# A change to a kernel

A Trainium2 kernel in raw Bass. Each change is traced through the code before it is run; then its result is given, and at the end why.

## The inputs

From the reference program:

~~~python
D_MODEL = 1024
BATCH = 1
SEQ = 1024
DEPTH = 2
DEC_BATCH = 8
DEC_SEQ = 16
PAST_LEN = 128
CHUNK = 64
N_A_LAYERS = DEPTH // 2
N_B_LAYERS = DEPTH - N_A_LAYERS
RET_HEADS = 4
RET_DK = D_MODEL // RET_HEADS
RET_DV = 2 * RET_DK
RET_QK_W = RET_HEADS * RET_DK
RET_VW = RET_HEADS * RET_DV
RET_IN = 2 * RET_QK_W + 2 * RET_VW
ROPE_BASE = 10000.0
FOX_HEADS = 8
FOX_KV_HEADS = 4
FOX_GROUP = FOX_HEADS // FOX_KV_HEADS
FOX_DH = 128
FOX_W = FOX_HEADS * FOX_DH
FOX_IN = 2 * FOX_W
KV_W = FOX_KV_HEADS * FOX_DH
KV_OUT = 2 * KV_W + FOX_HEADS
Q_BLOCK = 128
EPS = 1e-6
kernel_name = 'yoco_retention_fox_streaming_step'
F32 = jnp.float32
_drawn_inputs = setup_inputs
def setup_inputs(seed: int = 0) -> dict:
    key = jax.random.key(seed)
    ks = jax.random.split(key, 32)
    D = D_MODEL
    nrm = jax.random.normal
    s_d = D ** -0.5
    return {
        'x_prompt': nrm(ks[0], (BATCH, SEQ, D), F32),
        'x_sample': nrm(ks[1], (DEC_BATCH, DEC_SEQ, D), F32),
        'state_ret': 0.05 * nrm(ks[2], (N_A_LAYERS, DEC_BATCH, RET_HEADS, RET_DK, RET_DV), F32),
        'cache_k': nrm(ks[3], (DEC_BATCH, PAST_LEN, FOX_KV_HEADS, FOX_DH), F32),
        'cache_v': nrm(ks[4], (DEC_BATCH, PAST_LEN, FOX_KV_HEADS, FOX_DH), F32),
        'cache_logf': jax.nn.log_sigmoid(2.0 + nrm(ks[5], (DEC_BATCH, PAST_LEN, FOX_HEADS), F32)),
        'c_prompt': nrm(ks[6], (BATCH, D), F32),
        'c_sample': nrm(ks[7], (DEC_BATCH, D), F32),
        'a_norm_g': 1.0 + 0.02 * nrm(ks[8], (N_A_LAYERS, D), F32),
        'a_ada_w': 0.5 * s_d * nrm(ks[9], (N_A_LAYERS, D, 3 * D), F32),
        'a_ada_b': 0.02 * nrm(ks[10], (N_A_LAYERS, 3 * D), F32),
        'a_w_in': s_d * nrm(ks[11], (N_A_LAYERS, D, RET_IN), F32),
        'a_gn_g': 1.0 + 0.02 * nrm(ks[12], (N_A_LAYERS, RET_VW), F32),
        'a_w_out': (RET_VW ** -0.5) * nrm(ks[13], (N_A_LAYERS, RET_VW, D), F32),
        'kv_norm_g': 1.0 + 0.02 * nrm(ks[14], (D,), F32),
        'kv_ada_w': 0.5 * s_d * nrm(ks[15], (D, 2 * D), F32),
        'kv_ada_b': 0.02 * nrm(ks[16], (2 * D,), F32),
        'kv_w': s_d * nrm(ks[17], (D, KV_OUT), F32),
        'kv_fb': 2.0 + 0.1 * nrm(ks[18], (FOX_HEADS,), F32),
        'k_norm_g': 1.0 + 0.02 * nrm(ks[19], (FOX_DH,), F32),
        'b_norm_g': 1.0 + 0.02 * nrm(ks[20], (N_B_LAYERS, D), F32),
        'b_ada_w': 0.5 * s_d * nrm(ks[21], (N_B_LAYERS, D, 3 * D), F32),
        'b_ada_b': 0.02 * nrm(ks[22], (N_B_LAYERS, 3 * D), F32),
        'b_w_in': s_d * nrm(ks[23], (N_B_LAYERS, D, FOX_IN), F32),
        'b_q_norm_g': 1.0 + 0.02 * nrm(ks[24], (N_B_LAYERS, FOX_DH), F32),
        'b_w_out': (FOX_W ** -0.5) * nrm(ks[25], (N_B_LAYERS, FOX_W, D), F32),
    }
def setup_inputs(seed=0):
    import zlib
    import numpy as np
    out = dict(_drawn_inputs(seed))
    spreads = {}
    factors = {'cache_logf': 6.835,
     'a_gn_g': 8.0,
     'kv_norm_g': 2.98,
     'k_norm_g': 2.89,
     'b_norm_g': 8.0,
     'b_ada_b': 7.695,
     'b_q_norm_g': 8.0}
    for name, (base, spread) in spreads.items():
        noise = np.random.default_rng([zlib.crc32(name.encode()), seed]).standard_normal(out[name].shape)
        drawn = base * np.exp(spread * noise) if base else spread * noise
        out[name] = __import__('jax').numpy.asarray(drawn.astype(out[name].dtype))
    for name, factor in factors.items():
        out[name] = (out[name] * factor).astype(out[name].dtype)
    return out
~~~

## The kernel

This version passes the check below. Parts that the changes do not touch are left out, as marked.

~~~python
from contextlib import ExitStack, contextmanager
import numpy as np
import concourse.bass as bass
from concourse import mybir
F32 = mybir.dt.float32
F32R = mybir.dt.float32r
ALU = mybir.AluOpType
ACT = mybir.ActivationFunctionType
AX = mybir.AxisListType
P = 128
D = 1024
SEQ = 1024
DEC_BATCH, DEC_SEQ, PAST = 8, 16, 128
TOKENS = SEQ + DEC_BATCH * DEC_SEQ
TILES = TOKENS // P
PT = SEQ // P
RH, DK, DV = 4, 256, 512
VW = RH * DV
FH, KVH, DH = 8, 4, 128
KT = D // P
CW = 512
SUBS = 4
KS = KT // SUBS
NB3 = 384
EPS = 1e-6
NEG = -1.0e30
ROPE_BASE = 10000.0
BR = 32
def tables():
    f = np.float32
    pos = np.concatenate([np.arange(SEQ), PAST + np.tile(np.arange(DEC_SEQ), DEC_BATCH)]).astype(f)
    half = DK // 2
    inv = np.power(f(ROPE_BASE), -np.arange(half, dtype=f) / f(half)).astype(f)
    ang = (inv[:, None] * pos[None, :]).astype(f)
    lg = np.log1p(-np.exp2(-5.0 - np.arange(RH, dtype=np.float64)))
    i = np.arange(P)
    ks = DK ** -0.5
    diff = i[None, :] - i[:, None]
    same = (i[None, :] // DEC_SEQ) == (i[:, None] // DEC_SEQ)
    intra = np.stack([np.where(diff >= 0, np.exp(np.maximum(diff, 0) * g), 0) * ks for g in lg], 1)
    intra_s = np.stack([np.where((diff >= 0) & same, np.exp(np.maximum(diff, 0) * g), 0) * ks for g in lg], 1)
    ones = np.ones((P, 1, 1))
    qdec = ones * np.stack([np.exp((i + 1.0) * g) for g in lg], 0)[None]
    loc = i % DEC_SEQ
# ... lines 45 to 51 stand in the diff
    for j in range(4):
        sel_gate[BR * j + DEC_BATCH, 0, j, :] = 1
        for b in range(DEC_BATCH):
            sel_gate[BR * j + b, 1, j, b * DEC_SEQ:(b + 1) * DEC_SEQ] = 1
    sel_bias = np.zeros((4, 4, BR))
    for j in range(4):
        sel_bias[j, j] = 1
    mask = np.where(i[None, :] <= i[:, None], 0, NEG)
    sel_head = np.zeros((FH, FH, P))
    for h in range(FH):
        sel_head[h, h] = 1
    row_j, row_g, row_q = i // 32, (i // DEC_SEQ) % 2, i % DEC_SEQ
    sel_group = np.zeros((FH, KVH, P))
    for kv in range(KVH):
        sel_group[2 * kv + row_g, kv, i] = 1
    mask_s, own_s = np.zeros((P, 2, P)), np.zeros((P, 2, P))
    for r in range(2):
        b = 4 * r + row_j
        ok = (i[None, :] // DEC_SEQ == b[:, None]) & (loc[None, :] <= row_q[:, None])
        mask_s[:, r] = np.where(ok, 0, NEG)
        own_s[:, r] = i[None, :] == (b * DEC_SEQ + row_q)[:, None]
    t = dict(ident=np.eye(P), cos=np.cos(ang), sin=np.sin(ang), intra=intra, intra_s=intra_s,
             qdec=qdec, qdec_s=qdec_s, kdec=kdec, kdec_s=kdec_s, cdec=cdec, cdec_s=cdec_s,
             sel_gate=sel_gate, sel_bias=sel_bias, mask=mask, sel_head=sel_head, sel_group=sel_group,
             mask_s=mask_s, own_s=own_s)
    return {k: np.ascontiguousarray(v.reshape(v.shape[0], -1), dtype=f) for k, v in t.items()}
class Program:
    def __init__(self, nc, ctx, dram, table):
# ... lines 80 to 91 left out
        self.cT = self.sb("cT", [P, KT, BR])
        self.mod_a = [self.sb(f"mod_a{m}", [P, KT, DEC_BATCH + 1]) for m in range(3)]
        self.mod_b = [self.sb(f"mod_b{m}", [P, KT, DEC_BATCH + 1]) for m in range(3)]
    def sb(self, name, shape, dt=F32):
        return self.ctx.enter_context(self.nc.sbuf_tensor(name, shape, dt))
    def sem(self, name):
        return self.ctx.enter_context(self.nc.semaphore(name))
# ... lines 99 to 101 left out
    for n, sem in enumerate(sems):
# ... lines 103 to 106 left out
    def sem(name):
        taken.append(nc.alloc_semaphore(prefix + name))
        return taken[-1]
# ... lines 110 to 113 left out
    def __init__(self, eng, sem, start=0):
        self.eng, self.sem, self.n, self.base = eng, sem, start, 0
# ... lines 116 to 127 left out
def columns(w, row0, c0):
    def pieces(raw, r):
        return [(raw[:, k], w[bass.ds(r + row0 + k * P, P), c0:c0 + CW]) for k in range(KS)]
    return pieces
def head_columns(w, h):
    def pieces(raw, r):
        rows = w[bass.ds(r, KS * P), :].rearrange("(k p) c -> p k c", p=P)
        return [(raw[:, :, 0:DK], rows[:, :, h * DK:(h + 1) * DK]), (raw[:, :, DK:2 * DK], rows[:, :, D + h * DK:D + (h + 1) * DK])]
# ... lines 136 to 143 left out
def modulation(pr, dve, m, t):
    t = t.rearrange("p (c j b) -> p j c b", c=4, j=4)
    for jj in range(2):
        dve.tensor_copy(pr.mod_b[m][:, 4 * jj:4 * jj + 4, :], t[:, jj, :, 0:DEC_BATCH + 1])
    for jj in range(2):
        for c in range(4):
            ins = dve.tensor_scalar(pr.mod_a[m][:, 4 * jj + c, :], t[:, 2 + jj, c, 0:DEC_BATCH + 1], 1.0, pr.norm_g[:, m, 4 * jj + c:4 * jj + c + 1], ALU.add, ALU.mult)
    return ins
def condition(pr, x, x_rows, weight):
# ... lines 153 to 155 left out
    with ExitStack() as ctx:
        sb = lambda n, s, dt=F32: ctx.enter_context(nc.sbuf_tensor(n, s, dt))
        ps = lambda n, s: ctx.enter_context(nc.psum_tensor(n, s, F32))
        sem = ctx.enter_context(semaphores(nc, "ada_"))
        c_rows = sb("c_rows", [BR, D])
        c_silu = sb("c_silu", [BR, D])
        w = sb("ada_w_sb", [P, 4, 4, CW])
        bias = sb("ada_bias", [P, CW])
        rows = sb("ada_rows", [P, CW])
# ... lines 165 to 177 left out
        def _(sp):
            sp.wait_ge(c_ready, 1)
            sp.dma_start(c_rows[0:DEC_BATCH], dr["c_sample"]).then_inc(in_landed, 16)
            sp.dma_start(c_rows[DEC_BATCH:DEC_BATCH + 1], dr["c_prompt"]).then_inc(in_landed, 16)
# ... lines 182 to 192 left out
        def _(pool):
# ... lines 194 to 196 left out
            for j in range(4):
                pool.dma_start(bias[BR * j:BR * j + 9, :], dr["a_ada_b"][0:1, j * CW:(j + 1) * CW].to_broadcast([9, CW])).then_inc(b_landed, 16)
# ... lines 199 to 217 left out
        def _(pe):
            pe.wait_ge(s_silu, 1)
            for k in range(KT):
                ins = pe.transpose(ps_c[:, k * BR:(k + 1) * BR], c_silu[:, k * P:(k + 1) * P], pr.ident[0:BR, 0:BR])
            ins.then_inc(c_turned, 1)
            pe.wait_ge(cT_ready, 1)
            for k in range(KT):
                pe.wait_ge(w_landed[k % 4], 16 * (k // 4 + 1))
                for j in range(4):
                    ins = pe.matmul(ps_ada[BR * j:BR * (j + 1), :], pr.cT[:, k, :], w[:, k % 4, j, :],
                                    start=k == 0, stop=k == KT - 1, tile_position=(0, BR * j), skip_group_check=True)
                ins.then_inc(w_read, 1)
            pe.wait_ge(rows_ready, 1)
            for c in range(4):
                ins = pe.transpose(ps_t[:, c * P:(c + 1) * P], rows[:, c * P:(c + 1) * P], pr.ident[:, :])
            ins.then_inc(turned, 1)
        @block.vector
        def _(dve):
            dve.sem_inc(pr.raw_split, 2)
            dve.wait_ge(c_turned, 1)
            dve.tensor_copy(pr.cT[:, :, :], ps_c[:, 0:KT * BR]).then_inc(cT_ready, 1)
# ... lines 239 to 242 left out
            dve.tensor_tensor(rows[:, :], ps_ada[:, :], bias[:, :], ALU.add).then_inc(rows_ready, 1)
# ... lines 244 to 248 left out
            dve.tensor_scalar(stat[:, 1, :], stat[:, 0, :], 1.0 / D, EPS, ALU.mult, ALU.add).then_inc(me_done, 1)
            dve.wait_ge(rt_done, 1)
            dve.reciprocal(pr.rstd[:, :], stat[:, 2, :])
def project(pr, name, source, norm, mod, groups, chunk0, after, forget=False, gate_layer=None, residual=None, gain=None, sums=False, rows_here=None, side=False):
    nc, dr = pr.nc, pr.dram
    with ExitStack() as ctx:
        sb = lambda n, s, dt=F32: ctx.enter_context(nc.sbuf_tensor(f"{name}_{n}", s, dt))
        ps = lambda n, s: ctx.enter_context(nc.psum_tensor(f"{name}_{n}", s, F32))
        sem = ctx.enter_context(semaphores(nc, f"{name}_"))
# ... lines 258 to 298 left out
        if side:
# ... lines 300 to 302 left out
            sel_bias = part_of_x(4 * BR)[0:4].rearrange("p (j b) -> p j b", j=4)
            side_c = part_of_x(4 * BR).rearrange("p (s e b) -> p s e b", s=2, e=2)
# ... lines 305 to 368 left out
        def _(sp):
# ... lines 370 to 391 left out
            if side:
                side_load(0)
                sp.dma_start(sel_bias[:, :, :], pr.table["sel_bias"].rearrange("p (j b) -> p j b", j=4)).then_inc(side_tab, 16)
                for m, rows in (("a", slice(0, 2)), ("b", slice(2, 4))):
                    sp.dma_start(side_bias[rows, 0, :], dr[f"{m}_ada_b"][0:1, 4 * CW:6 * CW].rearrange("o (j c) -> (o j) c", c=CW)).then_inc(side_tab, 16)
# ... lines 397 to 405 left out
        def _(pool):
            if norm:
                for d in range(KT):
# ... lines 409 to 412 left out
                    pool.tensor_tensor(xs[:, d % 2].rearrange("p (t c) -> p t c", t=TILES), xv[:, :, d * P:(d + 1) * P],
                                       pr.rstd[:, :].rearrange("p (t o) -> p t o", o=1).to_broadcast([P, TILES, P]), ALU.mult).then_inc(xs_ready, 1)
# ... lines 415 to 463 left out
        def _(act):
# ... lines 465 to 482 left out
            for g in groups:
                def body(i, s, stop, head, g=g):
# ... lines 485 to 493 left out
                    if side:
                        if not (isinstance(i, int) and g is groups[0]):
                            act.wait_ge(side_used, 2 * c - 2)
                        act.copy(side_c[:, s, :, :], pr.cT[:, bass.ds(4 * i + 2 * s, 2), :]).then_inc(side_c_ready, 1)
# ... lines 498 to 531 left out
        def _(pe):
# ... lines 533 to 575 left out
            def side_start(r):
# ... lines 577 to 582 left out
                for j in range(4):
                    pe.matmul(ps_side[r][BR * j:BR * (j + 1), :], sel_bias[:, j, :], side_bias[:, r, :],
                              start=True, stop=True, tile_position=(0, BR * j), skip_group_check=True)
            def side_steps(r, c, s):
                pe.wait_ge(side_c_ready, c + 1)
                for e in range(2):
                    pe.wait_ge(side_landed[e], 32 * c + 32)
                    for j in range(4):
                        ins = pe.matmul(ps_side[r][BR * j:BR * (j + 1), :], side_c[:, s, e, :], side_w[e][:, j, :],
                                        start=False, stop=True, tile_position=(0, BR * j), skip_group_check=True)
# ... lines 593 to 627 left out
        def _(dve):
# ... lines 629 to 635 left out
            def modulated(d):
# ... lines 637 to 640 left out
                if mod is None:
                    dve.tensor_scalar(z.rearrange("p (a c) -> p a c", a=3), src[:, :, 0:NB3], gain[:, d:d + 1], None, ALU.mult).then_inc(ht_ready, 1)
                    return
                A, B = pr.mod_a[mod], pr.mod_b[mod]
                smp = z[:, SEQ:TOKENS].rearrange("p (b s) -> p b s", b=DEC_BATCH)
                per = [m[:, d, 0:DEC_BATCH].rearrange("p (b o) -> p b o", o=1).to_broadcast([P, DEC_BATCH, DEC_SEQ]) for m in (A, B)]
                dve.tensor_tensor(smp, src[:, 2, SEQ - 2 * NB3:NB3].rearrange("p (b s) -> p b s", b=DEC_BATCH), per[0], ALU.mult).then_inc(dve_own, 1)
                dve.tensor_scalar(z[:, 0:2 * NB3].rearrange("p (a c) -> p a c", a=2), src[:, 0:2, 0:NB3], A[:, d, DEC_BATCH:], B[:, d, DEC_BATCH:], ALU.mult, ALU.add)
                dve.tensor_scalar(z[:, 2 * NB3:SEQ], src[:, 2, 0:SEQ - 2 * NB3], A[:, d, DEC_BATCH:], B[:, d, DEC_BATCH:], ALU.mult, ALU.add)
                dve.wait_ge(dve_own, d + 1)
                dve.tensor_tensor(smp, smp, per[1], ALU.add).then_inc(ht_ready, 1)
# ... lines 652 to 671 left out
            def forget_gates():
# ... lines 673 to 675 left out
                fc.link(dve.tensor_scalar(f_sb[:, :], f_sb[:, :], f_bias[:, 0:1], None, ALU.add))
                fc.link(dve.tensor_scalar(f_abs[:, :], f_sb[:, :], -1.0, None, ALU.mult))
# ... lines 678 to 684 left out
            for g in groups:
# ... lines 686 to 688 left out
                def body(i, s, stop, head, g=g, k=k, per_chunk=per_chunk, start=start, nn=norm_no):
# ... lines 690 to 701 left out
                    for t in range(g["tiles"]):
# ... lines 703 to 705 left out
                        if k == "rotary" and t % 2:
# ... lines 707 to 713 left out
                            chain.link(dve.tensor_tensor(a, x1, co, ALU.mult))
                            chain.link(dve.tensor_tensor(b, x2, si, ALU.mult))
                            chain.link(dve.tensor_tensor(ost[:, (t - 1) % 4, 0:NB3], a, b, ALU.subtract))
                            chain.link(dve.tensor_tensor(a, x2, co, ALU.mult))
                            chain.link(dve.tensor_tensor(b, x1, si, ALU.mult))
                            dve.sem_inc(stage_read, 1)
                            chain.link(dve.tensor_tensor(ost[:, t % 4, 0:NB3], a, b, ALU.add))
                            dve.sem_inc(posted, 1)
                        elif k == "norm":
# ... lines 723 to 726 left out
                            chain.link(dve.tensor_tensor(tmp[:, 0, :], stage[:, slot, :], stage[:, slot, :], ALU.mult))
                            chain.link(dve.tensor_reduce(small[:, 0, 0, :], tmp[:, 0, :].rearrange("p (h c) -> p h c", h=4), AX.X, ALU.add))
                            n = g["post0"] + (2 * i + s) * TILES + t
                            dve.tensor_scalar(small[:, 0, 1, :], small[:, 0, 0, :], 1.0 / DH, EPS, ALU.mult, ALU.add).then_inc(root_in, 1)
# ... lines 731 to 735 left out
                            chain.link(dve.tensor_tensor(t4, st, r, ALU.mult))
                            dve.sem_inc(stage_read, 1)
                            if g["scale"] != 1.0:
                                chain.link(dve.scalar_tensor_tensor(os, t4, g["scale"], gb, ALU.mult, ALU.mult))
                            else:
                                chain.link(dve.tensor_tensor(os, t4, gb, ALU.mult))
                            dve.sem_inc(posted, 1)
                        elif k == "residual":
# ... lines 744 to 749 left out
                            chain.link(dve.tensor_tensor(tmp[:, t % 2, :], stage[:, slot, :], gate[:, int(t == PT), col:col + CW], ALU.mult))
                            dve.sem_inc(stage_read, 1)
                            dve.wait_ge(rin_landed[t % 3], 16 * (3 * (2 * i + s) + t // 3 + 1))
                            dve.tensor_tensor(ost[:, slot, :], tmp[:, t % 2, :], rin[:, t % 3], ALU.add).then_inc(posted, 1)
# ... lines 754 to 771 left out
                            modulation(pr, dve, m, ps_t[:, 2, :]).then_inc(side_mod, 1)
                chain.n = start + 2 * g["pairs"] * per_chunk
                chain.base = 0
            if sums:
                dve.wait_ge(sq_done, 2 * TILES)
                chain.link(dve.tensor_tensor(stat[:, 0, :], half_sums[:, 0:TILES], half_sums[:, TILES:2 * TILES], ALU.add))
                dve.tensor_scalar(stat[:, 1, :], stat[:, 0, :], 1.0 / D, EPS, ALU.mult, ALU.add).then_inc(me_done, 1)
                dve.wait_ge(rt_done, 1)
                dve.reciprocal(pr.rstd[:, :], stat[:, 2, :])
def retention(pr):
    nc, dr = pr.nc, pr.dram
    NH2 = DK // P
    with ExitStack() as ctx:
        sb = lambda n, s, dt=F32: ctx.enter_context(nc.sbuf_tensor(f"ret_{n}", s, dt))
        ps = lambda n, s: ctx.enter_context(nc.psum_tensor(f"ret_{n}", s, F32))
        sem = ctx.enter_context(semaphores(nc, "ret_"))
        qT = sb("qT", [P, NH2, TOKENS])
        kT = sb("kT", [P, NH2, TOKENS])
        v = sb("v", [P, TILES, DV])
# ... lines 791 to 797 stand in the diff
        k_str = sb("k_str", [P, 2, DK])
        q_dec = sb("q_dec", [P, 2, NH2, P])
        state = sb("state", [P, 2, NH2, DV])
        r_in = sb("r_in", [P, 2, 4, NH2, DV])
        normed = sb("normed", [P, 2, DV])
        ost = sb("ost", [P, 2, DV])
        st6 = sb("st6", [P, 2, 6])
        mv = sb("mv", [P, 2, 2])
        sc = sb("sc", [P, 2, 4])
        ps_s = ps("ps_s", [P, 2, 512])
        ps_o = ps("ps_o", [P, 2, 512])
        ps_u = ps("ps_u", [P, 2, 2, 512])
        FIRST = 2
        q0_in, v0_in = sem("q0_in"), sem("v0_in")
        tabs, q_in, v_in, vs_in, g_in = sem("tabs"), sem("q_in"), sem("v_in"), sem("vs_in"), sem("g_in")
        r_landed = [sem(f"r_landed{i}") for i in range(2)]
        r_stored = [sem(f"r_stored{i}") for i in range(2)]
        ost_stored = [sem(f"ost_stored{i}") for i in range(2)]
# ... lines 816 to 824 stand in the diff
            portions = (slice(0, FIRST), slice(FIRST, TILES))
            def load_qk(h, part):
                c, landed = slice(portions[part].start * P, portions[part].stop * P), (q0_in, q_in)[part]
                sp.dma_start(kT[:, :, c], dr["qkT"][bass.ds(h * 4 + 2, 2), :, c].rearrange("a p t -> p a t")).then_inc(landed, 16)
                sp.dma_start(qT[:, :, c], dr["qkT"][bass.ds(h * 4, 2), :, c].rearrange("a p t -> p a t")).then_inc(landed, 16)
            def load_v(h, part):
                a, b = portions[part].start, min(portions[part].stop, PT)
                sp.dma_start(v[:, a:b, :], dr["v"][a * P:b * P, bass.ds(h * DV, DV)].rearrange("(t p) c -> p t c", p=P)).then_inc((v0_in, v_in)[part], 16)
# ... lines 833 to 839 stand in the diff
                    for j in range(4):
                        sp.dma_start(r_in[:, par, j], dr["state_ret"][2 * j + par, bass.ds(h, 1)].rearrange("o (a p) c -> p (o a) c", p=P)).then_inc(r_landed[par], 16)
            load_qk(0, 0)
            load_v(0, 0)
            sp.dma_start(intra[:, 0], pr.table["intra"]).then_inc(tabs, 16)
            sp.dma_start(intra[:, 1], pr.table["intra_s"]).then_inc(tabs, 16)
            sp.dma_start(qdec[:, :, 0], pr.table["qdec"]).then_inc(tabs, 16)
            sp.dma_start(qdec[:, :, 1:3], pr.table["qdec_s"]).then_inc(tabs, 16)
            with nc.allow_non_contiguous_dma(reason="small tables, once"):
                sp.dma_start(kdec[:, :, 0:1], pr.table["kdec"]).then_inc(tabs, 16)
                sp.dma_start(kdec[:, :, 1:], pr.table["kdec_s"]).then_inc(tabs, 16)
            sp.dma_start(cdec[:, 0], pr.table["cdec"]).then_inc(tabs, 16)
            sp.dma_start(cdec[:, 1], pr.table["cdec_s"]).then_inc(tabs, 16)
            load_qk(0, 1)
            load_v(0, 1)
            load_rest(0)
            with sp.Fori(1, RH) as h:
                sp.wait_ge(scored, h * TILES + 1)
                sp.wait_ge(q_ready, h * TILES + 1)
                for part in range(2):
                    load_qk(h, part)
                sp.wait_ge(o_done, h * TILES + 1)
                for part in range(2):
                    load_v(h, part)
                load_rest(h)
        @block.tensor
        def _(pe):
            pe.sem_inc(o_done, 1)
            pe.sem_inc(upd, 1)
            pe.sem_inc(scored, 1)
            with pe.Fori(0, RH) as h:
                def scores(c):
                    pe.wait_ge(decayed, h * TILES + max(c, 1) + 1)
                    if c in (0, FIRST):
                        pe.wait_ge(q_in if c else q0_in, h * 32 + 32)
                    for a in range(NH2):
                        pe.matmul(ps_s[:, c % 2, 0:P], kT[:, a, c * P:(c + 1) * P], qT[:, a, c * P:(c + 1) * P], start=a == 0, stop=a == NH2 - 1)
                    for a in range(NH2):
                        ins = pe.transpose(ps_s[:, c % 2, P + a * P:P + (a + 1) * P], kT[:, a, c * P:(c + 1) * P], pr.ident[:, :])
                    ins.then_inc(scored, 1)
                def output(c):
                    o = ps_o[:, c % 2, :]
                    pe.wait_ge(n_done, h * TILES + max(c, 1) + 1)
                    pe.wait_ge(decayed, h * TILES + c + 3)
                    ins = pe.matmul(o, s_in[:, c % 2, :], v[:, c, :], start=True, stop=c == 0)
                    if c:
                        pe.wait_ge(q_ready, h * TILES + c + 2)
                        pe.wait_ge(state_new, h * U + c + 1)
                        for a in range(NH2):
                            ins = pe.matmul(o, q_dec[:, c % 2, a, :], state[:, (c - 1) % 2, a, :], start=False, stop=a == NH2 - 1)
                    ins.then_inc(o_done, 1)
                def update(n, keys):
                    pe.wait_ge(state_new, h * U + max(n, 1))
                    c = min(n, PT)
                    for a in range(NH2):
                        ins = pe.matmul(ps_u[:, n % 2, a, :], keys[:, a * P:(a + 1) * P], v[:, c, :], start=True, stop=True)
                    ins.then_inc(upd, 1)
                scores(0)
                for c in range(PT):
                    scores(c + 1)
                    if c in (0, FIRST):
                        pe.wait_ge(v_in if c else v0_in, h * 16 + 16)
# ... lines 902 to 914 stand in the diff
                    for a in range(NH2):
                        for j in range(4):
# ... lines 917 to 925 stand in the diff
            pool.sem_inc(q_ready, 1)
            pool.sem_inc(gated, 1)
            pool.wait_ge(tabs, 8 * 16)
            with pool.Fori(0, RH) as h:
                def queries(c):
                    if c in (0, FIRST):
                        pool.wait_ge(q_in if c else q0_in, h * 32 + 32)
                        stand(pool, pr)
                    if c < PT:
                        if c >= 2:
                            pool.wait_ge(o_done, h * TILES + c)
                            stand(pool, pr)
                        for a in range(NH2):
                            ins = pool.tensor_tensor(q_dec[:, c % 2, a, :], qT[:, a, c * P:(c + 1) * P], qdec[:, bass.ds(h, 1), 0, :].rearrange("p o i -> p (o i)"), ALU.mult)
                    else:
                        pool.wait_ge(o_done, h * TILES + PT + 1)
                        stand(pool, pr)
                        for par in range(2):
                            for a in range(NH2):
                                ins = pool.tensor_tensor(q_dec[:, par, a, :], qT[:, a, PT * P:], qdec[:, bass.ds(h, 1), 1 + par, :].rearrange("p o i -> p (o i)"), ALU.mult)
                    ins.then_inc(q_ready, 1)
                def gate_and_store(c):
# ... lines 948 to 951 left out
                    pool.tensor_tensor(ost[:, c % 2, :], normed[:, c % 2, :], g[:, c, :], ALU.mult).then_inc(gated, 1)
                    pool.wait_ge(gated, h * TILES + c + 2)
                    pool.dma_start(dr["o"][c * P:(c + 1) * P, bass.ds(h * DV, DV)], ost[:, c % 2, :]).then_inc(ost_stored[c % 2], 16)
# ... lines 955 to 957 left out
                        queries(c + 1)
                    gate_and_store(c)
            pool.wait_ge(ost_stored[0], 16 + RH * 16 * 5)
            pool.wait_ge(ost_stored[1], 16 + RH * 16 * 4)
        @block.scalar
        def _(act):
            act.sem_inc(n_done, 2)
            act.sem_inc(p_stored, 16)
            for s in range(2):
                act.sem_inc(r_stored[s], 64)
            with act.Fori(0, RH) as h:
                for c in range(TILES):
                    act.wait_ge(var, h * TILES + c + 1)
                    act.activation(sc[:, c % 2, 1:2], sc[:, c % 2, 0:1], ACT.Sqrt).then_inc(root, 1)
                    act.wait_ge(own, h * 6 * TILES + 6 * c + 6)
                    act.wait_ge(gated, h * TILES + c) if c >= 2 else act.wait_ge(gated, h * TILES + 1)
                    act.activation(normed[:, c % 2, :], ps_o[:, c % 2, :], ACT.Identity, bias=sc[:, c % 2, 3:4], scale=sc[:, c % 2, 2:3]).then_inc(scaled, 1)
                    act.wait_ge(scaled, h * TILES + c + 1)
# ... lines 976 to 992 stand in the diff
            dve.sem_inc(state_new, 1)
            dve.wait_ge(tabs, 8 * 16)
            with dve.Fori(0, RH) as h:
                def decay(c):
# ... lines 997 to 1013 stand in the diff
                        dve.wait_ge(state_new, h * U + c + 1)
                        dve.scalar_tensor_tensor(state[:, c % 2], state[:, (c - 1) % 2], cdec[:, 0, bass.ds(h, 1)], ps_u[:, c % 2], ALU.mult, ALU.add).then_inc(state_new, 1)
                def statistics(c):
                    dve.wait_ge(o_done, h * TILES + c + 2)
                    n = h * 6 * TILES + 6 * c
                    s, z = c % 2, sc[:, c % 2, :]
                    dve.wait_ge(n_done, h * TILES + max(c, 1) + 1)
                    dve.bn_stats(st6[:, s, :], ps_o[:, s, :]).then_inc(own, 1)
                    dve.wait_ge(own, n + 1)
                    stand(dve, pr)
                    dve.bn_aggr(mv[:, s, :], st6[:, s, :]).then_inc(own, 1)
                    dve.wait_ge(own, n + 2)
                    dve.tensor_scalar(z[:, 0:1], mv[:, s, 1:2], EPS, None, ALU.add).then_inc(own, 1)
                    dve.wait_ge(own, n + 3)
                    dve.sem_inc(var, 1)
                    dve.wait_ge(root, h * TILES + c + 1)
                    dve.reciprocal(z[:, 2:3], z[:, 1:2]).then_inc(own, 1)
                    dve.wait_ge(own, n + 4)
# ... lines 1032 to 1064 stand in the diff
    UNITS = G * PT + 2
    SCALE_L = (PT + 1) * P
    blocks = [u // G + 1 for u in range(G * PT)] + [2, 2]
    groups = [-(-b // 4) for b in blocks]
    first = [sum(groups[:u]) for u in range(UNITS + 1)]
    GROUPS = first[-1]
    with ExitStack() as ctx:
        sb = lambda n, s, dt=F32: ctx.enter_context(nc.sbuf_tensor(f"fox_{n}", s, dt))
        ps = lambda n, s: ctx.enter_context(nc.psum_tensor(f"fox_{n}", s, F32))
        sem = ctx.enter_context(semaphores(nc, "fox_"))
        work = sb("work", [P, 4 * TOKENS + 2 * SEQ])
        ones = work[0:FH, 4 * TOKENS:4 * TOKENS + SEQ]
        c_logf = work[0:FH, 4 * TOKENS + SEQ:4 * TOKENS + 2 * SEQ]
        qT = work[:, 0:2 * SEQ].rearrange("p (a c) -> p a c", a=G)
        s_sb = work[:, 2 * SEQ:4 * SEQ].rearrange("p (a c) -> p a c", a=2)
        pT = work[:, 4 * SEQ:5 * SEQ].rearrange("p (a c) -> p a c", a=2)
        kT = work[:, 5 * SEQ:5 * SEQ + TILES * P]
        logf_tok = sb("logf_tok", [P, TILES, FH])
        c_tok = sb("c_tok", [P, DEC_BATCH, FH])
        cum_c = sb("cum_c", [FH, DEC_BATCH * PAST])
# ... lines 1085 to 1102 left out
        ck = sb("ck", [P, DEC_BATCH, DH])
        cv = sb("cv", [P, DEC_BATCH, DH])
        gt = sb("gt", [P, G * PT + 2, DH])
        ckT = sb("ckT", [P, DEC_BATCH * P])
        qTs = sb("qTs", [P, DEC_BATCH, G, DEC_SEQ])
# ... lines 1108 to 1123 left out
        X = -(-(TILES + DEC_BATCH + G * TILES) // 4)
        items = ([("k", t) for t in range(PT)] + [("q", t * G + h) for h in range(G) for t in range(PT)]
                 + [("k", PT)] + [("q", PT * G + h) for h in range(G)] + [None] + [("c", b) for b in range(DEC_BATCH)])
        X0 = X - DEC_BATCH // 4
        SELF = 5
        block = ctx.enter_context(nc.Block())
        def stream_rows(n, r, name, heads=range(G)):
            for j in range(4):
                for h in heads:
                    p0, b = BR * j + DEC_SEQ * h, 4 * r + j
                    yield slice(p0, p0 + DEC_SEQ), dr[name][SEQ + b * DEC_SEQ:SEQ + (b + 1) * DEC_SEQ, bass.ds(n * G * DH + h * DH, DH)]
        def store_streams(eng, n, heads=range(G)):
            for r in range(2):
                u = G * PT + r
                eng.wait_ge(fin, n * UNITS + u + 2)
                for rows, dst in stream_rows(n, r, "o2", heads):
                    eng.dma_start(dst, ost[rows, u % 2, :]).then_inc(streams_out[u % 2], 16)
        @block.sync
        def _(sp):
# ... lines 1143 to 1149 left out
            def load_qk(n):
                kvc = bass.ds(n * DH, DH)
# ... lines 1152 to 1154 left out
                sp.dma_start(q[:, :, :], dr["q"][:, bass.ds(n * G * DH, G * DH)].rearrange("(t p) c -> p t c", p=P)).then_inc(qk_in, 16)
            def load_values(n):
                kvc = bass.ds(n * DH, DH)
# ... lines 1158 to 1160 left out
                sp.dma_start(gt[:, 0:G * PT].rearrange("p (t g) c -> p t (g c)", g=G), dr["g2"][0:SEQ, bass.ds(n * G * DH, G * DH)].rearrange("(t p) c -> p t c", p=P)).then_inc(g_in, 16)
            def load_stream_gates(n):
                for r in range(2):
                    for rows, src in stream_rows(n, r, "g2"):
                        sp.dma_start(gt[rows, G * PT + r], src).then_inc(gs_in, 16)
# ... lines 1166 to 1181 left out
        def _(pe):
# ... lines 1183 to 1191 left out
            for b in range(DEC_BATCH):
# ... lines 1193 to 1204 left out
            for n in range(KVH):
                for r in range(2):
# ... lines 1207 to 1209 left out
                    for j in range(4):
                        b = 4 * r + j
                        ins = pe.matmul(ps_o[BR * j:BR * (j + 1), m % 2, 0:P], sel_group[:, n, BR * j:BR * (j + 1)], cum_c[:, b * PAST:(b + 1) * PAST],
                                        start=True, stop=True, tile_position=(0, BR * j), skip_group_check=True)
                    ins.then_inc(nfs_done, 1)
            pe.wait_ge(nf_read, 2 + FH)
            with pe.Fori(0, KVH) as n:
# ... lines 1217 to 1228 left out
                def scores(u):
# ... lines 1230 to 1236 left out
                    else:
                        r = u - G * PT
                        rows = qTs[:, :, :, :].rearrange("p b g q -> p (b g q)")
                        pe.matmul(ps_s[:, u % 2, 0, P:2 * P], rows[:, r * P:(r + 1) * P], kT[:, SEQ:SEQ + P], start=True, stop=True, skip_group_check=True)
                        for j in range(4):
                            b = 4 * r + j
                            ins = pe.matmul(ps_s[BR * j:BR * (j + 1), u % 2, 0, 0:P], rows[:, b * BR:(b + 1) * BR], ckT[:, b * P:(b + 1) * P],
                                            start=True, stop=True, tile_position=(0, BR * j), skip_group_check=True)
# ... lines 1245 to 1252 left out
                def values(u, x):
# ... lines 1254 to 1260 left out
                    else:
                        r = u - G * PT
                        pe.matmul(o, pT[:, m % 2, P:2 * P], v[:, PT, :], start=True, stop=False, skip_group_check=True)
                        for j in range(4):
                            ins = pe.matmul(ps_o[BR * j:BR * (j + 1), u % 2, 0:DH], pT[:, m % 2, BR * j:BR * (j + 1)], cv[:, 4 * r + j, :],
                                            start=False, stop=True, tile_position=(0, BR * j), skip_group_check=True)
# ... lines 1267 to 1284 left out
        def _(act):
# ... lines 1286 to 1301 left out
            with act.Fori(0, KVH) as n:
                for x in range(X):
# ... lines 1304 to 1309 left out
                    elif x < X0:
                        act.copy(kT[:, SEQ:SEQ + P], src[:, 0:P])
                        for h in range(G):
                            ins = act.copy(qTs[:, :, h, :], src[:, (1 + h) * P:(2 + h) * P].rearrange("p (b q) -> p b q", q=DEC_SEQ))
# ... lines 1314 to 1317 left out
                def exp(u):
                    act.wait_ge(negm, n * UNITS + u + 1)
                    w = s_sb[:, u % 2, 0:blocks[u] * P]
                    act.activation(w, w, ACT.Exp, bias=mx[:, u % 3, 0:1], accum_out=mx[:, u % 3, 1:2]).then_inc(p_done, 1)
# ... lines 1322 to 1326 left out
                exp(0)
                for u in range(UNITS):
# ... lines 1329 to 1335 left out
                    if u + 1 < UNITS:
                        exp(u + 1)
# ... lines 1338 to 1341 left out
        def _(pool):
# ... lines 1343 to 1345 left out
            with nc.allow_non_contiguous_dma(reason="rows of eight"):
                pool.dma_start(dr["logf_prompt"].rearrange("(t p) h -> p t h", p=P), logf_tok[:, 0:PT, :]).then_inc(lf_stored, 16)
                pool.dma_start(dr["logf_sample"], logf_tok[:, PT, :]).then_inc(lf_stored, 16)
            with pool.Fori(0, KVH) as n:
                for u in range(UNITS):
# ... lines 1351 to 1359 left out
                    pool.tensor_tensor(ost[:, s, :], scaled[:, s, :], gt[:, u, :], ALU.mult).then_inc(fin, 1)
                    if u < G * PT:
                        pool.wait_ge(fin, n * UNITS + u + 2)
                        t, h = u // G, u % G
                        pool.dma_start(dr["o2"][t * P:(t + 1) * P, bass.ds(n * G * DH + h * DH, DH)], ost[:, s, :]).then_inc(stored[s], 16)
# ... lines 1365 to 1368 left out
        def _(dve):
# ... lines 1370 to 1375 left out
            chain.link(dve.tensor_tensor_scan(cum[:, :], ones[:, :], logf[:, 0:SEQ], 0.0, ALU.mult, ALU.add))
# ... lines 1377 to 1384 left out
            def stream_sums(b):
                c = slice(b * PAST, (b + 1) * PAST)
                chain.link(dve.tensor_tensor_scan(cum_c[:, c], ones[:, 0:PAST], c_logf[:, c], 0.0, ALU.mult, ALU.add))
                w = slice(b * DEC_SEQ, (b + 1) * DEC_SEQ)
                chain.link(dve.tensor_tensor_scan(cum_n[:, w], ones[:, 0:DEC_SEQ], logf[:, SEQ + b * DEC_SEQ:SEQ + (b + 1) * DEC_SEQ],
                                                  cum_c[:, (b + 1) * PAST - 1:(b + 1) * PAST], ALU.mult, ALU.add))
# ... lines 1391 to 1394 left out
            for b in range(2, DEC_BATCH):
# ... lines 1396 to 1398 left out
            for n in range(KVH):
                for r in range(2):
# ... lines 1401 to 1403 left out
                    chain.link(dve.tensor_tensor(own_t[:, :], f_new, own_s[:, r, :], ALU.mult))
                    chain.link(dve.tensor_reduce(fq_s[:, n, r:r + 1], own_t[:, :], AX.X, ALU.add))
                    chain.link(dve.tensor_scalar(nf_s[:, n, r, 0, :], ps_o[:, m % 2, 0:P], -1.0, None, ALU.mult))
                    chain.link(dve.scalar_tensor_tensor(nf_s[:, n, r, 1, :], f_new, -1.0, mask_s[:, r, :], ALU.mult, ALU.add))
# ... lines 1408 to 1411 left out
            with dve.Fori(0, KVH) as n:
                def softmax(u):
# ... lines 1414 to 1418 left out
                    if u < G * PT:
                        t, h = u // G, u % G
                        head = bass.ds(n * G + h, 1)
                        sv, pv = s_sb[:, s, 0:L], ps_s[:, s].rearrange("p a c -> p (a c)")[:, 0:L]
                        dve.scalar_tensor_tensor(sv, pv, fq[:, t, head], nf[:, head, 0:L].rearrange("p o c -> p (o c)"), ALU.add, ALU.add).then_inc(own, 1)
                        dve.wait_ge(own, own0 + 1)
                        dve.tensor_tensor(s_sb[:, s, L - P:L], s_sb[:, s, L - P:L], mask[:, :], ALU.add).then_inc(own, 1)
                    else:
                        r = u - G * PT
                        dve.scalar_tensor_tensor(s_sb[:, s, 0:L], ps_s[:, s, 0, 0:L], fq_s[:, bass.ds(n, 1), r:r + 1].rearrange("p o c -> p (o c)"),
                                                 nf_s[:, bass.ds(n, 1), r].rearrange("p o a c -> p (o a c)"), ALU.add, ALU.add).then_inc(own, 2)
# ... lines 1430 to 1448 left out
                dve.tensor_scalar(scaled[:, u % 2, :], ps_o[:, u % 2, 0:DH], mx[:, u % 3, 2:3], None, ALU.mult).then_inc(scales_used, 1)
def build(nc, dram, table):
    with ExitStack() as ctx:
# ... lines 1452 to 1459 left out
        def to_rows(name, c0=0):
            return lambda c, t: dr[name][t * P:(t + 1) * P, bass.ds(c * CW + c0, CW)]
        def split_rows(prompt, sample):
            return lambda c, t: dr[prompt][t * P:(t + 1) * P, :] if t < PT else dr[sample]
        def turned_rows(c, m):
            part, n, half = m // 6, m % 6 // 2, m % 2
            return dr["qkT"][bass.ds(c * 4 + part * 2 + half, 1), :, n * NB3:(n + 1) * NB3].rearrange("o p t -> p (o t)")
        qk = [head_columns(dr["a_w_in"], h) for h in range(RH)]
# ... lines 1468 to 1501 left out
_SHAPES = {
    "x_prompt": (SEQ, D), "x_sample": (P, D), "state_ret": (DEC_BATCH, RH, DK, DV),
    "cache_k": (DEC_BATCH, PAST, KVH * DH), "cache_v": (DEC_BATCH, PAST, KVH * DH), "cache_logf": (DEC_BATCH, PAST, FH),
    "c_prompt": (1, D), "c_sample": (DEC_BATCH, D),
# ... lines 1506 to 1509 left out
_OUTS = {
    "y_prompt": (SEQ, D), "y_sample": (P, D), "state_prompt": (RH, DK, DV), "k_prompt": (SEQ, KVH * DH), "v_prompt": (SEQ, KVH * DH),
    "logf_prompt": (SEQ, FH), "state_sample": (DEC_BATCH, RH, DK, DV), "k_sample": (P, KVH * DH), "v_sample": (P, KVH * DH), "logf_sample": (P, FH),
}
_FINAL = {
    "y_prompt": (1, SEQ, D), "y_sample": (DEC_BATCH, DEC_SEQ, D), "state_prompt": (1, 1, RH, DK, DV), "k_prompt": (1, SEQ, KVH, DH),
    "v_prompt": (1, SEQ, KVH, DH), "logf_prompt": (1, SEQ, FH), "state_sample": (1, DEC_BATCH, RH, DK, DV),
    "k_sample": (DEC_BATCH, DEC_SEQ, KVH, DH), "v_sample": (DEC_BATCH, DEC_SEQ, KVH, DH), "logf_sample": (DEC_BATCH, DEC_SEQ, FH),
}
_SCRATCH = {
    "credit": (4, P),
    "gate": (P, 2, 2, D), "qkT": (4 * RH, P, TOKENS), "v": (TOKENS, VW), "g": (TOKENS, VW), "o": (TOKENS, VW),
    "x1a": (TOKENS, D), "x1": (TOKENS, D), "logf": (FH, TOKENS), "q": (TOKENS, D), "g2": (TOKENS, D), "o2": (TOKENS, D),
}
def kernel(**inputs):
# ... lines 1525 to 1528 left out
    for name, shape in _SHAPES.items():
        arrays[f"in_{name}"] = np.ascontiguousarray(inputs[name]).reshape(shape)
# ... lines 1531 to 1541 left out
~~~

## The check

Each version is built for the chip and then run in the instruction-level simulator with its race detector on. The run must end, and the outputs must be finite and agree with the reference within bounds. A version can fail by a data race, a semaphore race, a deadlock, NaN or inf, wrong values, a read of memory that it has not written, or a refusal by the build. The simulator fills memory that was never written with NaN and refuses most reads of bytes that still belong to an earlier tile.

## Change 1, to the kernel above

~~~diff
--- before.py
+++ after.py
@@ -45,7 +45,7 @@
     par = (i // DEC_SEQ) % 2
     qdec_s = ones[..., None] * np.stack([[np.exp((loc + 1.0) * g) * (par == p) for p in range(2)] for g in lg], 0)[None]
     kdec = np.stack([np.exp((P - 1.0 - i) * g) * ks for g in lg], 1)
-    kdec_s = np.stack([np.exp((DEC_SEQ - 1.0 - loc) * g)[:, None] * ks * (i[:, None] // DEC_SEQ == np.arange(DEC_BATCH)) for g in lg], 1)
+    kdec_s = np.stack([np.exp((DEC_SEQ - 1.0 - loc) * g)[:, None] * ks * (par[:, None] == np.arange(2)) for g in lg], 1)
     cdec = np.ones((P, 1)) * np.exp(P * lg)[None]
     cdec_s = np.ones((P, 1)) * np.exp(DEC_SEQ * lg)[None]
     sel_gate = np.zeros((P, 2, 4, P))
@@ -791,7 +791,7 @@
         g = sb("g", [P, TILES, DV])
         intra = sb("intra", [P, 2, RH, P])
         qdec = sb("qdec", [P, RH, 3, P])
-        kdec = sb("kdec", [P, RH, 1 + DEC_BATCH])
+        kdec = sb("kdec", [P, RH, 3])
         cdec = sb("cdec", [P, 2, RH])
         s_in = sb("s_in", [P, 2, P])
         k_tok = sb("k_tok", [P, 2, DK])
@@ -816,9 +816,12 @@
         p_stored = sem("p_stored")
         scored, decayed, q_ready = sem("scored"), sem("decayed"), sem("q_ready")
         upd, state_new, str_k, o_done = sem("upd"), sem("state_new"), sem("str_k"), sem("o_done")
+        row_upd = [sem(f"row_upd{j}") for j in range(4)]
         own, var, root, scaled, n_done, gated = sem("own"), sem("var"), sem("root"), sem("scaled"), sem("n_done"), sem("gated")
-        PAIRS = DEC_BATCH
-        U = PT + PAIRS
+        STEPS = 2 * NH2
+        U = PT + 4 * STEPS
+        UP = PT
+        ps_q = ps_u[:, :, :, :].rearrange("p a b c -> p (a b) c")
         block = ctx.enter_context(nc.Block())
         @block.sync
         def _(sp):
@@ -833,7 +836,7 @@
             def load_rest(h):
                 sp.wait_ge(gated, h * TILES + 1)
                 sp.dma_start(g[:, :, :], dr["g"][:, bass.ds(h * DV, DV)].rearrange("(t p) c -> p t c", p=P)).then_inc(g_in, 16)
-                sp.wait_ge(upd, h * U + 1)
+                sp.wait_ge(upd, h * UP + 1)
                 sp.dma_start(v[:, PT, :], dr["v"][SEQ:TOKENS, bass.ds(h * DV, DV)]).then_inc(vs_in, 16)
                 for par in range(2):
                     sp.wait_ge(r_stored[par], h * 64 + 64)
@@ -902,13 +905,10 @@
                     pe.wait_ge(decayed, h * TILES + c + 3)
                     update(c, k_tok[:, c % 2, :])
                     output(c)
-                pe.wait_ge(vs_in, h * 16 + 16)
-                for m in range(2):
-                    pe.wait_ge(str_k, h * PAIRS + m + 1)
-                    update(PT + m, k_str[:, m % 2, :])
                 pe.wait_ge(n_done, h * TILES + PT + 1)
                 pe.wait_ge(decayed, h * TILES + PT + 3)
                 pe.wait_ge(q_ready, h * TILES + PT + 2)
+                pe.wait_ge(vs_in, h * 16 + 16)
                 pe.matmul(ps_o[:, PT % 2, :], s_in[:, PT % 2, :], v[:, PT, :], start=True, stop=False, skip_group_check=True)
                 for par in range(2):
                     pe.wait_ge(r_landed[par], h * 64 + 64)
@@ -917,9 +917,14 @@
                             ins = pe.matmul(ps_o[BR * j:BR * (j + 1), PT % 2, :], q_dec[:, par, a, BR * j:BR * (j + 1)], r_in[:, par, j, a, :],
                                             start=False, stop=par == 1 and a == NH2 - 1, tile_position=(0, BR * j), skip_group_check=True)
                 ins.then_inc(o_done, 1)
-                for m in range(2, PAIRS):
-                    pe.wait_ge(str_k, h * PAIRS + m + 1)
-                    update(PT + m, k_str[:, m % 2, :])
+                for step in range(STEPS):
+                    par, a = step // NH2, step % NH2
+                    pe.wait_ge(str_k, h * 2 + par + 1)
+                    for j in range(4):
+                        pe.wait_ge(state_new, h * U + PT + 1 + (4 * (step - 1) + j + 1 if step else 0))
+                        rows = slice(BR * j, BR * (j + 1))
+                        ins = pe.matmul(ps_q[:, j, :], k_str[rows, par, a * P:(a + 1) * P], v[rows, PT, :], start=True, stop=True, tile_position=(BR * j, 0))
+                        ins.then_inc(row_upd[j], 1)
         @block.gpsimd
         def _(pool):
             credit(pool, pr, ost_stored)
@@ -976,17 +981,18 @@
                     act.sem_inc(n_done, 1)
                 act.wait_ge(state_new, h * U + PT + 1)
                 act.dma_start(dr["state_prompt"][bass.ds(h, 1)].rearrange("o (a p) c -> p (o a) c", p=P), state[:, (PT - 1) % 2]).then_inc(p_stored, 16)
-                for m in range(PAIRS):
+                for m in range(DEC_BATCH):
                     par, j = m // 4, m % 4
-                    act.wait_ge(state_new, h * U + PT + m + 2)
+                    act.wait_ge(state_new, h * U + PT + 1 + 4 * (par * NH2 + NH2 - 1) + j + 1)
                     act.dma_start(dr["state_sample"][2 * j + par, bass.ds(h, 1)].rearrange("o (a p) c -> p (o a) c", p=P), r_in[:, par, j]).then_inc(r_stored[par], 16)
             act.wait_ge(p_stored, 16 + 16 * RH)
             for s in range(2):
                 act.wait_ge(r_stored[s], 64 + 64 * RH)
-        def stream_state(dve, h, m):
-            par, j = m // 4, m % 4
-            dve.wait_ge(upd, h * U + PT + m + 2)
-            dve.scalar_tensor_tensor(r_in[:, par, j], r_in[:, par, j], cdec[:, 1, bass.ds(h, 1)], ps_u[:, (PT + m) % 2], ALU.mult, ALU.add).then_inc(state_new, 1)
+        def stream_state(dve, h, step):
+            par, a = step // NH2, step % NH2
+            for j in range(4):
+                dve.wait_ge(row_upd[j], h * STEPS + step + 1)
+                dve.scalar_tensor_tensor(r_in[:, par, j, a], r_in[:, par, j, a], cdec[:, 1, bass.ds(h, 1)], ps_q[:, j], ALU.mult, ALU.add).then_inc(state_new, 1)
         @block.vector
         def _(dve):
             dve.sem_inc(decayed, 2)
@@ -997,17 +1003,17 @@
                     dve.wait_ge(scored, h * TILES + c + 2)
                     if c >= 2:
                         dve.wait_ge(o_done, h * TILES + c)
-                        dve.wait_ge(upd, h * U + c)
+                        dve.wait_ge(upd, h * UP + c)
                     else:
                         dve.wait_ge(o_done, h * TILES + 1)
-                        dve.wait_ge(upd, h * U + 1)
+                        dve.wait_ge(upd, h * UP + 1)
                     dve.tensor_tensor(s_in[:, c % 2, :], ps_s[:, c % 2, 0:P], intra[:, int(c == PT), bass.ds(h, 1), :].rearrange("p o i -> p (o i)"), ALU.mult)
                     if c < PT:
                         dve.tensor_scalar(k_tok[:, c % 2, :], ps_s[:, c % 2, P:3 * P], kdec[:, bass.ds(h, 1), 0:1].rearrange("p o i -> p (o i)"), None, ALU.mult).then_inc(decayed, 1)
                     else:
                         dve.tensor_copy(k_tok[:, c % 2, :], ps_s[:, c % 2, P:3 * P]).then_inc(decayed, 1)
                 def new_state(c):
-                    dve.wait_ge(upd, h * U + c + 2)
+                    dve.wait_ge(upd, h * UP + c + 2)
                     if c == 0:
                         dve.tensor_copy(state[:, 0], ps_u[:, 0]).then_inc(state_new, 1)
                     else:
@@ -1032,33 +1038,24 @@
                     dve.tensor_scalar(z[:, 3:4], mv[:, s, 0:1], z[:, 2:3], None, ALU.mult).then_inc(own, 1)
                     dve.wait_ge(own, n + 5)
                     dve.tensor_scalar(z[:, 3:4], z[:, 3:4], -1.0, None, ALU.mult).then_inc(own, 1)
-                def stream_keys(m):
-                    par, j = m // 4, m % 4
-                    if m >= 2:
-                        dve.wait_ge(upd, h * U + PT + m)
-                    dve.tensor_scalar(k_str[:, m % 2, :], k_tok[:, PT % 2, :], kdec[:, bass.ds(h, 1), 1 + 2 * j + par:2 + 2 * j + par].rearrange("p o i -> p (o i)"), None, ALU.mult).then_inc(str_k, 1)
+                def stream_keys():
+                    for par in range(2):
+                        dve.tensor_scalar(k_str[:, par, :], k_tok[:, PT % 2, :], kdec[:, bass.ds(h, 1), 1 + par:2 + par].rearrange("p o i -> p (o i)"), None, ALU.mult).then_inc(str_k, 1)
                 decay(0)
                 for c in range(PT):
                     decay(c + 1)
                     if c == PT - 1:
                         dve.wait_ge(decayed, h * TILES + TILES + 2)
-                        for m in range(2):
-                            stream_keys(m)
+                        stream_keys()
                     if c == 0:
                         dve.wait_ge(p_stored, h * 16 + 16)
                     new_state(c)
                     statistics(c)
-                for m in range(2, 4):
-                    stream_keys(m)
                 dve.wait_ge(o_done, h * TILES + TILES + 1)
-                for m in range(2):
-                    stream_state(dve, h, m)
+                stream_state(dve, h, 0)
                 statistics(PT)
-                for m in range(4, PAIRS):
-                    stream_keys(m)
-                    stream_state(dve, h, m - 2)
-                stream_state(dve, h, PAIRS - 2)
-                stream_state(dve, h, PAIRS - 1)
+                for step in range(1, STEPS):
+                    stream_state(dve, h, step)
 def attention(pr):
     nc, dr = pr.nc, pr.dram
     G = FH // KVH
~~~

### Trace

1. Hunks in order.
- `kdec_s`: last axis goes from `DEC_BATCH` to 2, masked by `par`.
- `kdec`: SBUF tile `[P, RH, 9]` becomes `[P, RH, 3]`.
- Semaphores: four new `row_upd[j]`; `STEPS = 4`, `U = 8 + 16 = 24`, `UP = 8`; `ps_q` is a view of `ps_u`, four banks of 512 fp32.
- `load_rest`: the `upd` wait before the load of `v[:, PT, :]` goes from `h * U + 1` to `h * UP + 1`.
- PE: `update(PT + m, ...)` is removed at both places, the `vs_in` wait moves, and row-tiled matmuls over `step`, `j` are added.
- Activation queue: new thresholds on `state_new` for the sample-state stores.
- DVE: `stream_state` works on `r_in[:, par, j, a]` from `ps_q[:, j]`; the `upd` waits use `UP`; `stream_keys` makes two keys and has lost its own waits.

2. Table and mask. `par = (i // 16) % 2`, and rows 32j..32j+31 hold streams 2j (par 0) and 2j+1 (par 1). A key masked by `par` and cut to `rows` leaves exactly stream 2j+par. `r_in[:, par, j]` is loaded from `state_ret[2 * j + par]`, so the product goes to the right state. The stacked table is [128, 4, 2], flattened to 8 columns, and `kdec[:, :, 1:]` also has 4×2. The reads `1 + par:2 + par` reach columns 1 and 2. These close.

3. Operand legality of the new matmul. `k_str[rows, par, a*128:...]` has K=32, M=128; `v[rows, PT, :]` has K=32, N=512; both start at partition 32j, and `tile_position=(BR * j, 0)` agrees with that and with an output at partition 0. The Trainium skill on TensorE says the row comes from the operands' start partition and the column from the output's. Output is 512 fp32, one bank. Are two row tiles ever in one bank? `ps_q[:, j]` gives bank j to row tile j alone within the steps. Full-array updates used the same banks earlier, so that case needs step 4.

4. PSUM order. `state_new` starts at 1 and gains 8 in the prompt, so it reads 24h+9 after `new_state(7)`. Step 0 waits for `h*U + 9`, so all full-array results have been read by then. Step 1, j=0 waits for 24h+10, which is `stream_state` of step 0, j=0, the reader of bank 0. Step 3, j=3 waits for 24h+9+8+4 = 24h+21, the reader of step 2, j=3. The last step brings 24h+25. The next head's `update(0)` waits for 24(h+1)+1 = 24h+25, so it follows all sixteen reads. These banks are ordered.

5. Does `row_upd` count right? PE increments each one once per step, four per head; DVE waits `h*4 + step + 1`. First trip 1, last trip of h=3: 16. One engine increments each, so no other increment can meet the wait.

6. `k_str`, written by DVE with no wait in `stream_keys`. The next head writes it at c=7. By then DVE has passed `row_upd[j] >= 4(h+1)` for every j, which all of the previous head's matmuls completed to reach. `str_k` is 2h+par+1 on PE and two increments per head on DVE. Key reads of `k_tok[:, 0]` follow the `decayed` wait at 9h+11, with the initial 2 plus nine per head. Closed.

7. `r_in`. DVE writes only after `o_done >= 9h+10`, the last read of `r_in` by the output matmuls, which had waited for `r_landed`. The stores: par 0, j=0 waits 24h+9+4+1 = 24h+14, which is step 1, j=0, the second half a=1; par 1, j=3 waits 24h+25. Each store therefore follows both halves. The next load waits `r_stored[par] >= 64h+64`. Closed.

8. `upd` on DVE. It now starts at 1 and gains 8 per head. `new_state(c)` waits 8h+c+2, i.e. update c; for c=7, 8h+9, which is reachable. `decay(c)` for c=8 waits 8h+8, i.e. update 6, the previous reader of `k_tok[:, 0]`. `decay(0)` waits 8h+1, all earlier prompt updates. Closed.

9. `v[:, PT, :]`, written by SP in `load_rest(h)`. Who reads it in head h-1? The output matmul `v[:, PT, :]`, and the new ones `v[rows, PT, :]` in steps 0 to 3. In the old form, the readers after the output were `update(PT + m, ...)`, counted in `upd`, and `h * U + 1` with U=16 covered all eight. Now the stream matmuls increment only `row_upd[j]`, and `upd >= h * UP + 1` for h=1 is 9, met when `update(7)` of head 0 ends, before any stream step.

10. Do other SP waits cover it? For h=1, in order:
- `scored >= 10`: the scores of head 0, including tile 8.
- `q_ready >= 10`: the queries of head 0.
- `o_done >= 10`: PE's tile 8 output; its increment comes before the step loop in PE's stream.
- `gated >= 10`: initial 1 plus nine gates, so the gate of tile 8.
- `upd >= 9`: met as above.
Then `sp.dma_start(v[:, PT, :], ...)`. The `r_stored` waits, which would follow the last step through the stores, stand after this DMA.

11. Does `gated >= 10` imply the steps indirectly? Gate 8 needs `scaled`, which needs `own >= 54`, which needs `statistics(PT)`. DVE issues `stream_state(dve, h, 0)` before it, so step 0's matmuls are ordered. Steps 1 to 3 are not: `for step in range(1, STEPS)` comes after `statistics(PT)`. PE's step 2, j=0 needs `state_new >= 14`, i.e. `stream_state` of step 1, issued after the statistics. Nothing on the path statistics → activation → gate → SP waits for that.

12. Does it overlap in time? After the statistics, DVE still has 12 instructions of 512 fp32 reading PSUM, each above 500 ns at 0.96 GHz. PE's steps 2 and 3 are paced by them, so its last matmul on `v[96:128, PT]` comes several µs later. Meanwhile one activation and one Pool multiply lead to `gated`, and SP issues the `g` load and then the `v` load. The DMA's `then_inc(vs_in)` orders only later readers. Write and read of the same SBUF bytes are unordered for h=1, 2, 3.

13. Deadlock? Head 0's `vs_in` needs only initial values. The moved `vs_in` wait stands before the tile 8 output, and its load waits for nothing of the same head. Step 0 needs `new_state(7)`, and DVE waits for `o_done` before reading `row_upd`; neither cycle closes. Removed PE updates carry no leftover `str_k` wait.

14. Weighing. The layout, the mask, the banks and the new counts hold. The fault is the sample values: `h * UP + 1` no longer covers the readers of `v[:, PT, :]`. It is met at head 1's load, before any output could be compared, and wrong values could only be its consequence. The forecast is a data race in SBUF between SP's load and PE's row-tiled matmuls of steps 1 to 3.

Verdict before the run: it fails with a data race (chance of passing: 5 in 100).

### Result

The version failed with a data race.

~~~text
RaceCondition: Single-core race (core 0)
WRITE(ret_v) without proper synchronization with prior op READ(ret_v) which is PE instruction #3220, but this WRITE is only synchronized with PE instructions through #3215. The current op is SDMA packets on HWDGE queue of SP (qSPDynamicHW) engines 0,1,2,3,4,5,6,7,8,9,10,11,12,13,14,15 (#211 on engine 0).
Prior Instruction I-5545 :  PE Matmult wait:S[ret_state_new]>=R[PE_tmp_5542] out=[dt.float32@ret_ps_u_set:[[2048, 128], [1, 512]]] in=[dt.float32@ret_v_set+4096:[[4608, 32], [1, 512]], dt.float32@ret_k_str_set+256:[[512, 32], [1, 128]]] start_tensor_calc=True stop_tensor_calc=True tile_size=(32, 128) tile_position=(0, 0)  update:S[ret_row_upd0]++1
Current Instruction I-5240 :  SP DMACopy out=[dt.float32@ret_v_set+4096:[[4608, 128], [1, 512]], R64[SP_bcreg0_lo:SP_bcreg0_hi]] in=[dt.float32@scratch_v_set:R[SP_tmp_5238][[2048, 128], [1, 512]], R64[SP_bcreg0_lo:SP_bcreg0_hi]] queue=qSPDynamicHW mode=Copy oob_is_err=True cce_op=AluOpType.bypass single_packet=False ant_dge_precooked=True  update:S[ret_vs_in]+=16
~~~

## Trying a fix

Steps 9 to 11 found this. The write is SP's load of `v[:, PT, :]` (`ret_v_set+4096`); the read, PE #3220 on `ret_k_str_set+256` with `ret_row_upd0`, is step 2, j=0. SP is ordered only through #3215. `state_new` at 24h+1 covers every stream reader.

~~~diff
--- before.py
+++ after.py
@@ -837,5 +837,5 @@
                 sp.wait_ge(gated, h * TILES + 1)
                 sp.dma_start(g[:, :, :], dr["g"][:, bass.ds(h * DV, DV)].rearrange("(t p) c -> p t c", p=P)).then_inc(g_in, 16)
-                sp.wait_ge(upd, h * UP + 1)
+                sp.wait_ge(state_new, h * U + 1)
                 sp.dma_start(v[:, PT, :], dr["v"][SEQ:TOKENS, bass.ds(h * DV, DV)]).then_inc(vs_in, 16)
                 for par in range(2):
~~~

DVE reaches `state_new` 24h+1 only after passing all four `row_upd` waits of the previous head's last step, so every PE read of the tile precedes the load. Head 0 passes on the initial 1. No cycle appears, since finishing head h-1 needs none of head h's loads, and only DVE increments `state_new`. What remains is a second fault that the early race hid, for instance in the row-tiled matmuls or the stores. Chance of passing: 88 in 100.

The patched version passed the check.

The pass confirms the order: `state_new` at `h * U + 1` puts every stream matmul before the reload. The patch cures the fault and keeps the change whole. It orders a little more than the fault needs: the load now also waits for DVE's last update of `r_in`, where waits on the four `row_upd[j]` would need the matmuls alone. The printed lines show no other place to mend. The patched version was not run on a chip.

## Why change 1 failed

The rule that decides is the message's: a write must be synchronized with the earlier read of the same bytes. Before the change, `upd` at `h * U + 1` counted all eight `update(PT + m, ...)` of the previous head, and so guarded the reload. The Trainium skill's architecture page calls unsynced concurrent access to one memory a real hazard, so a chip could multiply old keys with the next head's `v`.

The trace in hindsight. The forecast before the run was right, and steps 9 to 11 decided it.

Step 9 has a slip: "the readers after the output were `update(PT + m, ...)`" with "all eight". Two of the eight (m = 0, 1) came before the tile 8 output and six after it. The old wait, 17 for h=1, did cover all eight.

The overlap times of step 12 are an estimate, but the race does not rest on them. The patched version keeps the bank layout and the `r_in` thresholds of steps 3, 4 and 7, and takes its new wait from the count that step 4 worked out for the next head's `update(0)`.

To carry over. When a change moves the last readers of a buffer from one semaphore to another, find every wait that used the old count to guard a reload of that buffer. Recount which reader each remaining wait reaches, through other engines too.
